# Reordering the attention value product around the last step of the block inverse in the mixer stage, with new PSUM banks for that step's result

A Trainium2 kernel in raw Bass, reviewed for correctness before it was run.

## The reference

~~~python
import math
import jax, jax.numpy as jnp
from jax import lax
import numpy as np
D_MODEL = 1024
BATCH = 1
SEQ = 2048
DEPTH = 1
PLE_DIM = 256
RWKV_HEADS = 8
RWKV_HEAD_DIM = 64
RWKV_WIDTH = RWKV_HEADS * RWKV_HEAD_DIM
DECAY_LORA = 64
AAA_LORA = 64
MV_LORA = 32
GATE_LORA = 128
LNX_EPS = 64e-5
SWA_Q_HEADS = 8
SWA_KV_HEADS = 2
SWA_HEAD_DIM = 64
SWA_GROUP = SWA_Q_HEADS // SWA_KV_HEADS
SWA_WIDTH = SWA_Q_HEADS * SWA_HEAD_DIM
SWA_KV_WIDTH = SWA_KV_HEADS * SWA_HEAD_DIM
WINDOW = 128
BLOCK = 128
ATTN_SCALE = 1.0 / math.sqrt(SWA_HEAD_DIM)
REL_BUCKETS = 32
REL_MAX_DIST = 128
MIX_WIDTH = RWKV_WIDTH + SWA_WIDTH
D_FF = 4 * D_MODEL
NORM_EPS = 1e-6
RWKV_COLS = 3 * RWKV_WIDTH + DECAY_LORA + AAA_LORA + GATE_LORA
SWA_COLS = SWA_WIDTH + 2 * SWA_KV_WIDTH
IN_COLS = RWKV_COLS + SWA_COLS
kernel_name = "hymba_rwkv7_swa_sink_hybrid"
def rms_norm(x, g):
    xf = x.astype(jnp.float32)
    y = xf * lax.rsqrt(jnp.mean(xf * xf, axis=-1, keepdims=True) + NORM_EPS)
    return (y * g.astype(jnp.float32)).astype(x.dtype)
def token_shift(z, mu):
    prev = jnp.concatenate([jnp.zeros_like(z[:, :1]), z[:, :-1]], axis=1)
    return z + (prev - z) * mu
def t5_causal_bucket(dist):
    max_exact = REL_BUCKETS // 2
    n = jnp.maximum(dist, 0)
    nf = jnp.maximum(n, 1).astype(jnp.float32)
    large = max_exact + (jnp.log(nf / max_exact) / math.log(REL_MAX_DIST / max_exact)
                         * (REL_BUCKETS - max_exact)).astype(jnp.int32)
    large = jnp.minimum(large, REL_BUCKETS - 1)
    return jnp.where(n < max_exact, n, large)
def rwkv7_scan(r, decay, k, v, kk, a):
    def step(state, inp):
        r_t, w_t, k_t, v_t, kk_t, a_t = inp
        sa = jnp.einsum('bhvk,bhk->bhv', state, -kk_t)
        state = (state * w_t[:, :, None, :]
                 + sa[..., None] * (kk_t * a_t)[:, :, None, :]
                 + v_t[..., None] * k_t[:, :, None, :])
        y = jnp.einsum('bhvk,bhk->bhv', state, r_t)
        return state, y
    B, S, H, N = r.shape
    xs = tuple(jnp.swapaxes(t, 0, 1) for t in (r, decay, k, v, kk, a))
    s0 = jnp.zeros((B, H, N, N), jnp.float32)
    _, y = lax.scan(step, s0, xs)
    return jnp.swapaxes(y, 0, 1)
def swa_sink_attention(q, k, v, sinks, rel_bias):
    B, S = q.shape[0], q.shape[1]
    nb = S // BLOCK
    f32 = jnp.float32
    qb = q.astype(f32).reshape(B, nb, BLOCK, SWA_KV_HEADS, SWA_GROUP, SWA_HEAD_DIM)
    kb = k.astype(f32).reshape(B, nb, BLOCK, SWA_KV_HEADS, SWA_HEAD_DIM)
    vb = v.astype(f32).reshape(B, nb, BLOCK, SWA_KV_HEADS, SWA_HEAD_DIM)
    def with_prev(t):
        prev = jnp.concatenate([jnp.zeros_like(t[:, :1]), t[:, :-1]], axis=1)
        return jnp.concatenate([prev, t], axis=2)
    kw, vw = with_prev(kb), with_prev(vb)
    qi = jnp.arange(BLOCK)[:, None] + BLOCK
    ki = jnp.arange(2 * BLOCK)[None, :]
    dist = qi - ki
    blk = jnp.arange(nb)[:, None, None]
    valid = (dist >= 0) & (dist < WINDOW) & (blk * BLOCK + ki[None] - BLOCK >= 0)
    bias = rel_bias.astype(f32)[t5_causal_bucket(dist)]
    bias = jnp.transpose(bias, (2, 0, 1)).reshape(SWA_KV_HEADS, SWA_GROUP, BLOCK, 2 * BLOCK)
    logits = jnp.einsum('bnqhgd,bnkhd->bnhgqk', qb, kw) * ATTN_SCALE + bias
    logits = jnp.where(valid[None, :, None, None], logits, -jnp.inf)
    sink = sinks.astype(f32).reshape(SWA_KV_HEADS, SWA_GROUP)[None, None, :, :, None, None]
    m = jnp.maximum(jnp.max(logits, axis=-1, keepdims=True), sink)
    e = jnp.exp(logits - m)
    probs = e / (jnp.sum(e, axis=-1, keepdims=True) + jnp.exp(sink - m))
    out = jnp.einsum('bnhgqk,bnkhd->bnqhgd', probs, vw)
    return out.reshape(B, S, SWA_WIDTH).astype(q.dtype)
def setup_inputs(seed: int = 0) -> dict:
    key = jax.random.key(seed)
    ks = iter(jax.random.split(key, 40))
    f32 = jnp.float32
    def nrm(shape, scale):
        return jax.random.normal(next(ks), shape, f32) * scale
    def gain(shape):
        return 1.0 + nrm(shape, 0.05)
    L, Lm1 = DEPTH, DEPTH - 1
    return {
        "x": nrm((BATCH, SEQ, D_MODEL), 1.0),
        "p": nrm((DEPTH, BATCH, SEQ, PLE_DIM), 1.0),
        "norm_mix_g": gain((L, D_MODEL)),
        "w_in": nrm((L, D_MODEL, IN_COLS), D_MODEL ** -0.5),
        "mu_shift": jax.random.uniform(next(ks), (L, RWKV_COLS), f32),
        "w0": jax.random.uniform(next(ks), (L, RWKV_WIDTH), f32, -5.0, 0.0),
        "w_up": nrm((L, DECAY_LORA, RWKV_WIDTH), 0.1),
        "a0": nrm((L, RWKV_WIDTH), 0.1),
        "a_up": nrm((L, AAA_LORA, RWKV_WIDTH), 0.5 * AAA_LORA ** -0.5),
        "g_up": nrm((L, GATE_LORA, RWKV_WIDTH), GATE_LORA ** -0.5),
        "vres_down": nrm((Lm1, D_MODEL, MV_LORA), D_MODEL ** -0.5),
        "mu_vres": jax.random.uniform(next(ks), (Lm1, MV_LORA), f32),
        "v0": 1.0 + nrm((Lm1, RWKV_WIDTH), 0.1),
        "vres_up": nrm((Lm1, MV_LORA, RWKV_WIDTH), 0.5 * MV_LORA ** -0.5),
        "k_k": 0.85 + nrm((L, RWKV_WIDTH), 0.05),
        "k_a": 1.0 + nrm((L, RWKV_WIDTH), 0.05),
        "r_k": nrm((L, RWKV_HEADS, RWKV_HEAD_DIM), 0.1),
        "lnx_g": gain((L, RWKV_WIDTH)),
        "lnx_b": nrm((L, RWKV_WIDTH), 0.01),
        "sinks": nrm((L, SWA_Q_HEADS), 1.0),
        "rel_bias": nrm((REL_BUCKETS, SWA_Q_HEADS), 0.5),
        "w_out": nrm((L, MIX_WIDTH, D_MODEL), MIX_WIDTH ** -0.5),
        "norm_mlp_g": gain((L, D_MODEL)),
        "w_ff_up": nrm((L, D_MODEL, D_FF), D_MODEL ** -0.5),
        "w_ff_down": nrm((L, D_FF, D_MODEL), D_FF ** -0.5),
        "ple_proj": nrm((L, PLE_DIM, D_MODEL), PLE_DIM ** -0.5),
        "ple_norm_g": gain((L, D_MODEL)),
        "ple_gate": nrm((L, D_MODEL, D_MODEL), D_MODEL ** -0.5),
        "final_norm_g": gain((D_MODEL,)),
    }
def reference(x, p, norm_mix_g, w_in, mu_shift, w0, w_up, a0, a_up, g_up,
              vres_down, mu_vres, v0, vres_up, k_k, k_a, r_k, lnx_g, lnx_b,
              sinks, rel_bias, w_out, norm_mlp_g, w_ff_up, w_ff_down,
              ple_proj, ple_norm_g, ple_gate, final_norm_g):
    f32 = jnp.float32
    B, S = x.shape[0], x.shape[1]
    H, N = RWKV_HEADS, RWKV_HEAD_DIM
    v_first = None
    for i in range(DEPTH):
        h = rms_norm(x, norm_mix_g[i])
        w_cols = w_in[i]
        if i > 0:
            w_cols = jnp.concatenate([w_cols, vres_down[i - 1]], axis=1)
        z = h @ w_cols
        zs = token_shift(z[..., :RWKV_COLS].astype(f32), mu_shift[i].astype(f32))
        o = np.cumsum([RWKV_WIDTH, RWKV_WIDTH, RWKV_WIDTH, DECAY_LORA, AAA_LORA])
        r, k, v = zs[..., :o[0]], zs[..., o[0]:o[1]], zs[..., o[1]:o[2]]
        xw, xa, xg = zs[..., o[2]:o[3]], zs[..., o[3]:o[4]], zs[..., o[4]:]
        w = -jax.nn.softplus(-(w0[i].astype(f32) + jnp.tanh(xw) @ w_up[i].astype(f32))) - 0.5
        decay = jnp.exp(-jnp.exp(w))
        if i == 0:
            v_first = v
        else:
            zv = token_shift(z[..., IN_COLS:].astype(f32), mu_vres[i - 1].astype(f32))
            v = v + (v_first - v) * jax.nn.sigmoid(v0[i - 1].astype(f32) + zv @ vres_up[i - 1].astype(f32))
        a = jax.nn.sigmoid(a0[i].astype(f32) + xa @ a_up[i].astype(f32))
        g = jax.nn.sigmoid(xg) @ g_up[i].astype(f32)
        kk = (k * k_k[i].astype(f32)).reshape(B, S, H, N)
        kk = kk / jnp.maximum(jnp.linalg.norm(kk, axis=-1, keepdims=True), 1e-12)
        k = k * (1.0 + (a - 1.0) * k_a[i].astype(f32))
        rh, kh, vh = r.reshape(B, S, H, N), k.reshape(B, S, H, N), v.reshape(B, S, H, N)
        y = rwkv7_scan(rh, decay.reshape(B, S, H, N), kh, vh, kk, a.reshape(B, S, H, N))
        ym = jnp.mean(y, axis=-1, keepdims=True)
        yv = jnp.mean(jnp.square(y - ym), axis=-1, keepdims=True)
        y = ((y - ym) * lax.rsqrt(yv + LNX_EPS)).reshape(B, S, RWKV_WIDTH)
        y = (y * lnx_g[i].astype(f32) + lnx_b[i].astype(f32)).reshape(B, S, H, N)
        y = y + jnp.sum(rh * kh * r_k[i].astype(f32), axis=-1, keepdims=True) * vh
        rwkv_out = (y.reshape(B, S, RWKV_WIDTH) * g).astype(x.dtype)
        zq = z[..., RWKV_COLS:RWKV_COLS + SWA_WIDTH].reshape(B, S, SWA_Q_HEADS, SWA_HEAD_DIM)
        zk = z[..., RWKV_COLS + SWA_WIDTH:RWKV_COLS + SWA_WIDTH + SWA_KV_WIDTH].reshape(B, S, SWA_KV_HEADS, SWA_HEAD_DIM)
        zvv = z[..., RWKV_COLS + SWA_WIDTH + SWA_KV_WIDTH:IN_COLS].reshape(B, S, SWA_KV_HEADS, SWA_HEAD_DIM)
        swa_out = swa_sink_attention(zq, zk, zvv, sinks[i], rel_bias)
        x = x + jnp.concatenate([rwkv_out, swa_out], axis=-1) @ w_out[i]
        u = rms_norm(x, norm_mlp_g[i])
        x = x + jnp.square(jax.nn.relu(u @ w_ff_up[i])) @ w_ff_down[i]
        e = rms_norm(p[i] @ ple_proj[i], ple_norm_g[i])
        x = x + e * jax.nn.sigmoid(x @ ple_gate[i])
    return rms_norm(x, final_norm_g)
_drawn_inputs = setup_inputs
def setup_inputs(seed=0):
    import zlib
    import numpy as np
    out = dict(_drawn_inputs(seed))
    spreads = {}
    factors = {'w_up': 3.183,
     'a0': 3.799,
     'k_k': 14.715,
     'k_a': 2.73,
     'lnx_g': 3.455,
     'lnx_b': 30.276,
     'sinks': 8.0,
     'ple_norm_g': 3.36,
     'rel_bias': 3.228}
    for name, (base, spread) in spreads.items():
        noise = np.random.default_rng([zlib.crc32(name.encode()), seed]).standard_normal(out[name].shape)
        drawn = base * np.exp(spread * noise) if base else spread * noise
        out[name] = __import__('jax').numpy.asarray(drawn.astype(out[name].dtype))
    for name, factor in factors.items():
        out[name] = (out[name] * factor).astype(out[name].dtype)
    return out
~~~

## The kernel before

This version passed the check below.

Parts that the change does not touch are left out, as marked.

~~~python
from contextlib import ExitStack
import numpy as np
import concourse.bass as bass
from concourse import mybir
F32 = mybir.dt.float32
F32R = mybir.dt.float32r
ALU = mybir.AluOpType
ACT = mybir.ActivationFunctionType
AX = mybir.AxisListType
P = 128
SEQ, D, PLE, FF = 2048, 1024, 256, 4096
DK = D // P
TILES = SEQ // P
HEADS, HD = 8, 64
RW = HEADS * HD
PAIRS = RW // P
RWT = 14
ZT = 20
CH = 64
BUCKETS = 32
PADC = P
DECAY = float(np.exp(-0.5))
NEG = -1e30
NORM_EPS, LNX_EPS = 1e-6, 64e-5
EXT = 3 * P
HG, HGD = 4, FF // 4
TBK = 512
BLOCKS = SEQ // TBK
TPB = TBK // P
SUB = 32
LEVELS = 5
SEEN = P // SUB + 1
KEYS = SEEN * SUB
PV = {}
# ... lines 35 to 39 left out
NPV = _at
CC = {}
# ... lines 42 to 46 left out
NCC = _at
def shape_constants():
# ... lines 49 to 62 left out
    put("chunk_start", np.tile(np.arange(P) % CH != 0, (P, 1)))
# ... lines 64 to 95 left out
NORM_PE = upto("turn", 4)
NORM_DVE = [f"{s}{j}" for j in range(TPB) for s in ("inv", "xn")] + upto("lo", DK)
NORM_ACT = [f"{s}{j}" for j in range(TPB) for s in ("ss", "rms")] + upto("hi", DK)
PROJ_PE = upto("z", ZT)
PROJ_ACT = upto("copy", ZT)
PROJ_DVE = [f"{s}{f}" for f in range(RWT) for s in ("first", "diff", "zs", "keep")]
MIX_PE = (["lora", "gate", "norm", "beta", "alpha", "kappa"] + upto("score", 4) + ["bonus", "av", "att0", "mz0", "mz1", "att1",
           "mz2", "mz3", "mz4", "q", "b", "pv", "uw",
           "sa0", "grow0", "sa1", "grow1", "y", "out"])
MIX_ACT = ["tanh", "sig_g", "kk_sq", "sw", "av", "p_inc", "p_inv", "p_exc", "gate", "beta_t", "avt",
# ... lines 106 to 109 left out
MIX_DVE = (["kk_raw", "cum", "ascale", "kk_max", "kk_inv", "cumx", "kmod", "kka", "v_t", "alpha", "beta", "rk", "kappa", "ends", "rho", "alpha_t", "kappa_t"]
           + upto("mask", 4) + ["init", "up0", "m0", "yb", "corner"] + logits_of(0) + level_of(1) + ["v_turn"] + level_of(2) + probs_of(0) + level_of(3) + logits_of(1)
           + level_of(4) + [f"z{LEVELS}", "inv_t", "inv", "xt64", "q"] + probs_of(1)
           + ["b", "wT", "sa0", "grow0", "state0", "sa1", "y_sum", "y_mean", "y", "y_sq", "grow1", "state1", "y_var", "y_inv", "y_norm", "rw", "rw_yb", "rw_gate"])
MIX_STEPS = 26
# ... lines 115 to 119 left out
FIN_PE = (each("out", 2, 4) + upto("turn", DK)
# ... lines 121 to 127 left out
FIN_ACT = (upto("ss0_", 4) + upto("ss1_", 3) + upto("hi", 4) + ["ss1_3"] + [f"hi{k}" for k in range(4, DK)] + ["rms", "inv_row"]
# ... lines 129 to 131 left out
FIN_DVE = (each("out_add", 2, 4) + upto("lo", 4) + ["ss"] + [f"lo{k}" for k in range(4, DK)] + ["inv"]
# ... lines 133 to 136 left out
END_ACT = upto("sum0_", 4) + ["sum1_0", "rms0"] + [f"{s}{j - (s == 'left')}" for j in range(1, 4) for s in ("sum1_", "rms", "left")] + ["left3"]
END_DVE = upto("gained", 4) + ["rest"] + [f"{s}{j}" for j in range(4) for s in ("inv", "right")]
LAST_ACT = upto("fss", 4) + upto("frms", 4)
LAST_DVE = [f"{s}{j}" for j in range(4) for s in ("finv", "fout")]
FIN_CHUNKS = 8 + HG * 16 + 2 + 8
BESIDE_PROJ = (4, 6, 6, 9, 9, 11, 13, 14, 15, 17, 19, 21, 22, 24, 25, 26, 27, 28, 30, 31, 32, 34, 35, 35, 37, 39, 39, 40, 40, 41, 42,
# ... lines 143 to 145 left out
BESIDE_FIN = (0, 2, 2, 3, 3, 6, 6, 8, 11, 13, 19, 23, 25, 27, 29, 30, 32, 33, 34, 35, 36, 37, 39, 39, 41, 41, 42, 42, 42, 46, 46,
# ... lines 147 to 173 left out
STAGES = {}
# ... lines 175 to 178 left out
def finish_layer(nc, x, p, mixT, out, params, consts, ple_g, final_g, w_out, w_up, w_down, w_ple, w_gate, first_block):
# ... lines 180 to 182 left out
    with ExitStack() as ctx:
        sb = lambda n, s, d=F32: ctx.enter_context(nc.sbuf_tensor(n, s, d))
        sem = lambda n: ctx.enter_context(nc.semaphore(n))
        ps = ctx.enter_context(nc.psum_tensor("ps", [P, 8, 512], F32))
# ... lines 187 to 216 left out
        small = sb("small", [P, 256])
        ax = small[:, :].rearrange("p (q t) -> p q t", q=HEADS)
        grow = small[:, :].rearrange("p (f v) -> p f v", f=PAIRS)
        beta_t, alpha_t, kappa_t, v_t = sb("beta_t", [P, RW]), sb("alpha_t", [P, RW]), sb("kappa_t", [P, RW]), sb("v_t", [P, RW])
# ... lines 221 to 225 left out
        ysum, yvar = sb("ysum", [P, HEADS]), sb("yvar", [P, HEADS])
        xx = work[:, SW, :].rearrange("p (o q t) -> p o q t", o=2, q=HEADS)
        avt, xt64 = work[:, CUM, :], work[:, PINV, :].rearrange("p (q t) -> p q t", q=HEADS)
        wT = four(KK)
        sa, y, ysq = work[:, AV, :], work[:, KM, :], work[:, T1, :]
# ... lines 231 to 239 left out
        half64 = lambda a: slice(a * HD, (a + 1) * HD)
        sub32 = lambda i: slice(i * SUB, (i + 1) * SUB)
        M0, M1, M2, M3 = 4, 5, 6, 7
        hT = ((h_hi, h_lo), (act_hi, act_lo))
        norm_bank = lambda b, k: 2 + k % 2 if b else k
# ... lines 245 to 267 left out
        CONSTS = 7
        proj_chunk = lambda b, f: b * ZT + f
        fin_chunk = lambda b, i: BLOCKS * ZT + b * FIN_CHUNKS + i
        LAST_CHUNK = fin_chunk(BLOCKS - 1, FIN_CHUNKS - 1)
# ... lines 272 to 291 left out
        with nc.Block() as block:
            @block.sync
            def _(sp):
# ... lines 295 to 312 left out
                def load_qkv(t):
# ... lines 314 to 320 left out
                    for i in range(P // SUB):
                        m0 = 0 if t else P // SUB - i
                        cols = slice(t * P + (i + m0) * SUB, t * P + (i + SEEN) * SUB)
                        sp.dma_start(v_raw[sub32(i), :, m0 * SUB:], zT[ZT - 1, :, cols].rearrange("(b d) t -> d b t", d=SUB)).then_inc(qkv_in, 16)
                def load_rw(t):
                    stored_z(t)
                    sp.dma_start(zs[:, :, :], zT[0:RWT, :, PADC + t * P:PADC + (t + 1) * P].rearrange(
                        "f p t -> p f t")).then_inc(rw_in, 16)
                def load_v(t):
                    stored_z(t)
                    for i in range(P // SUB):
                        cols = slice(PADC + t * P + i * SUB, PADC + t * P + (i + 1) * SUB)
                        sp.dma_start(kappa_t[sub32(i), :].rearrange("d (b t) -> d b t", t=SUB),
                                     zT[8:12, :, cols].rearrange("f (b d) t -> d (f b) t", d=SUB)).then_inc(v_in, 16)
                def load_h(b):
# ... lines 336 to 450 left out
            def _(pe):
                T = nc.tensor
# ... lines 453 to 478 left out
                def proj(b):
                    hi, lo = hT[b % 2]
                    for f in range(ZT):
# ... lines 482 to 486 left out
                        if b == 0 and f == 1:
                            pe.wait_ge(ext_in, 32)
                            pe.wait_ge(relb_one, 1)
                            T.matmul(ps[0:HEADS, M0, 0:EXT], relb, oneh, start=True, stop=True).then_inc(ext_ps, 1)
                        dst = ps[:, f % 2, :]
                        for k in range(DK):
# ... lines 493 to 507 left out
                def mix(t):
# ... lines 509 to 511 left out
                    def scores(r):
                        for j in (2 * r, 2 * r + 1):
                            for i in range(P // SUB):
                                for kv in range(2):
                                    rows = half64(kv)
                                    mm = T.matmul(ps[sub32(i), M1 + kv, (j % 2) * KEYS:(j % 2 + 1) * KEYS], qT[rows, j, sub32(i)],
                                                  kT[rows, i * SUB:i * SUB + KEYS], start=True, stop=True)
                        mm.then_inc(mix_pe.mark(f"att{r}"), 1)
                    def probs_by_values():
                        for m in range(SEEN):
                            for i in range(P // SUB):
                                for kv in range(2):
                                    mm = T.matmul(ps[half64(kv), M0 + i, 0:P], v_win[sub32(i), m, half64(kv)],
                                                  pt[sub32(i), kv, :, m * SUB:(m + 1) * SUB], start=(m == 0), stop=(m == SEEN - 1))
                        mm.then_inc(mix_pe.mark("pv"), 1)
                    def tokens_major(name, bank, src):
# ... lines 528 to 536 left out
                    for f in range(PAIRS):
                        T.matmul(ps[:, M3, f * P:(f + 1) * P], lora[0:HD, f * P:(f + 1) * P], zs[0:HD, 12, :], start=True, stop=True)
                        mm = T.matmul(ps[:, M0, f * P:(f + 1) * P], lora[HD:P, f * P:(f + 1) * P], zs[HD:P, 12, :], start=True, stop=True)
                    mm.then_inc(mix_pe.mark("lora"), 1)
                    for f in range(PAIRS):
                        mm = T.matmul(ps[:, M1, f * P:(f + 1) * P], gup[:, f * P:(f + 1) * P], zs[:, 13, :], start=True, stop=True)
                    mm.then_inc(mix_pe.mark("gate"), 1)
                    after(mix_act, "kk_sq")
# ... lines 545 to 552 left out
                    after(mix_dve, "beta")
                    tokens_major("beta", M1, four(AV))
                    tokens_major("alpha", M2, pp[:, 0, :, :])
                    after(mix_dve, "kappa")
# ... lines 557 to 564 left out
                    for g in range(2):
                        for f in (2 * g, 2 * g + 1):
                            for src, at in ((four(AV), 0), (four(KM), 2 * CH)):
                                for a in range(2):
                                    for c in range(2):
                                        at_f = (f % 2) * 4 * CH + at
                                        mm = T.matmul(ps[tok64(c), M0 + 2 * g + a, at_f:at_f + 2 * CH], src[half64(a), f, tok64(c)],
                                                      pp[half64(a), :, f, tok64(c)], start=True, stop=True)
                                    if f % 2 and at:
                                        mm.then_inc(mix_pe.mark(f"score{2 * g + a}"), 1)
                    yield
                    after(mix_dve, "mask0")
                    after(mix_dve, "mask1")
                    after(mix_dve, "mask2")
                    after(mix_dve, "mask3")
                    for n in range(2):
                        for a in range(2):
                            mm = T.matmul(ps[half64(a ^ n), M3 if n else M0, PAIRS * HD:], ones[half64(a), half64(a)],
                                          work[half64(a), KK, n * PAIRS * HD:(n + 1) * PAIRS * HD], start=True, stop=True)
                    mm.then_inc(mix_pe.mark("bonus"), 1)
                    for f, a, c in four_tiles:
                        h = 2 * f + a
                        mm = T.matmul(ps[held64(c, a), M3 if a else M0, f * HD:(f + 1) * HD], bm[tok64(c), h, 2, :],
                                      v_t[tok64(c), h * HD:(h + 1) * HD], start=True, stop=True)
                    mm.then_inc(mix_pe.mark("av"), 1)
                    pe.wait_ge(qkv_in, 16 * (2 + P // SUB) * (t + 1))
                    scores(0)
                    yield
                    for l in range(LEVELS):
                        after(mix_dve, f"m{l}" if l else "yb")
                        for q in range(HEADS):
                            for i in range(4):
                                mm = T.matmul(ps[sub32(i), M0, (l % 2) * 256 + q * SUB:(l % 2) * 256 + (q + 1) * SUB], ax[sub32(i), q, :],
                                              xx[sub32(i), 1, q, :], start=True, stop=True)
                        mm.then_inc(mix_pe.mark(f"mz{l}"), 1)
                        if l == 1:
                            after(mix_dve, "logit0")
                            scores(1)
                        yield
                    after(mix_dve, "inv")
                    for h in range(HEADS):
                        a, f = pair(h)
                        q = quad(f, a)
                        for c in range(2):
                            mm = T.matmul(ps[sub32(2 * c + 1), M0, q * SUB:(q + 1) * SUB], bm[sub32(2 * c), h, 0, SUB:], xx[sub32(2 * c), 0, q, :],
                                          start=True, stop=True)
                    mm.then_inc(mix_pe.mark("q"), 1)
                    yield
                    after(mix_dve, "q")
                    for q in range(HEADS):
                        for c in range(2):
                            mm = T.matmul(ps[sub32(2 * c), M0, 256 + q * SUB:256 + (q + 1) * SUB], ax[sub32(2 * c + 1), q, :], xx[sub32(2 * c + 1), 1, q, :],
                                          start=True, stop=True)
                    mm.then_inc(mix_pe.mark("b"), 1)
                    yield
                    after(mix_dve, "b")
                    after(mix_dve, "pt1")
                    probs_by_values()
                    yield
                    after(mix_dve, "xt64")
                    after(mix_act, "att")
                    for h in range(HEADS):
                        a, f = pair(h)
                        for c in range(2):
                            T.matmul(ps[half64(a), M0 + c, f * CH:(f + 1) * CH], alpha_t[tok64(c), h * HD:(h + 1) * HD],
                                     xt64[tok64(c), quad(f, a), :], start=True, stop=True)
                    for f, a, c in four_tiles:
                        h = 2 * f + a
                        mm = T.matmul(ps[held64(c, a), M2 + a, f * HD:(f + 1) * HD], xt64[tok64(c), quad(f, a), :],
                                      avt[tok64(c), h * HD:(h + 1) * HD], start=(f == 0), stop=False)
                    mm.then_inc(mix_pe.mark("uw"), 1)
                    yield
                    def state_grow(c):
                        for h in range(HEADS):
                            a, f = pair(h)
                            dst = ps[half64(a), M0 + c, f * HD:(f + 1) * HD]
                            mm = T.matmul(dst, beta_t[tok64(c), h * HD:(h + 1) * HD], sa[tok64(c), h * HD:(h + 1) * HD],
                                          start=False, stop=(f == PAIRS - 1))
                        mm.then_inc(mix_pe.mark(f"grow{c}"), 1)
                    after(mix_dve, "wT")
                    pe.wait_ge(set_up, 7)
                    if t:
                        pe.wait_ge(*mix_dve.done(t - 1, "state1"))
                    for h in range(HEADS):
                        a, f = pair(h)
                        mm = T.matmul(ps[held64(0, a), M2 + a, f * HD:(f + 1) * HD], wT[half64(a), f, tok64(0)], state[half64(a), 0, f, :],
                                      start=False, stop=(f == PAIRS - 1))
                    mm.then_inc(mix_pe.mark("sa0"), 1)
                    for h in range(HEADS):
                        a, f = pair(h)
                        for c in range(2):
                            T.matmul(ps[half64(a), M0 + c, f * HD:(f + 1) * HD], kappa_t[tok64(c), h * HD:(h + 1) * HD],
                                     v_t[tok64(c), h * HD:(h + 1) * HD], start=(f == 0), stop=False)
                    yield
                    after(mix_dve, "sa0")
                    state_grow(0)
                    yield
                    def into_y(f, a, c, stationary, moving, start, stop):
                        return T.matmul(ps[held64(c, a), M2 + a, (PAIRS + f) * HD:(PAIRS + f + 1) * HD], stationary, moving, start=start, stop=stop)
                    after(mix_dve, "state0")
# ... lines 665 to 685 left out
                    for f in range(PAIRS):
                        mm = T.transpose(ps[:, M0, f * P:(f + 1) * P], y[:, f * P:(f + 1) * P], ident)
                    mm.then_inc(mix_pe.mark("out"), 1)
                    yield
# ... lines 690 to 845 left out
            def _(act):
                S = nc.scalar
# ... lines 848 to 883 left out
                def bias_rows(f):
                    if f == 1:
                        act.wait_ge(ext_ps, 1)
                        S.activation(ext, ps[0:HEADS, M0, 0:EXT], ACT.Copy).then_inc(ext_sb, 1)
                        act.wait_ge(ext_sb, 1)
                        act.dma_start(bass.AP(skew, 0, [[P * EXT, HEADS], [1, EXT]]), ext).then_inc(row_st, 16)
# ... lines 890 to 893 left out
                    if f == 12:
                        act.wait_ge(skew_st, 16)
                        for i in range(P // SUB):
                            act.dma_start(bias[sub32(i), :, :], bass.AP(skew, P - 1, [[EXT - 1, SUB], [P * EXT, HEADS], [1, KEYS]])).then_inc(bias_in, 16)
                def proj(b):
                    for f in range(ZT):
# ... lines 900 to 926 left out
                def mix(t):
# ... lines 928 to 935 left out
                        o.then_inc(mix_act.mark(f"exp{r}"), 1)
                        S.activation(esink[:, :], gap[:, :], ACT.Exp).then_inc(mix_act.mark(f"esink{r}"), 1)
                    def copy(step, dst, src, made):
                        after(mix_pe, made)
                        S.activation(dst, src, ACT.Copy).then_inc(mix_act.mark(step), 1)
                    for step in range(MIX_STEPS):
                        if step == 0:
                            act.wait_ge(rw_in, 16 * (t + 1))
                            S.activation(zs[0:HD, 12, :], zs[0:HD, 12, :], ACT.Tanh).then_inc(mix_act.mark("tanh"), 1)
                            S.activation(zs[:, 13, :], zs[:, 13, :], ACT.Sigmoid).then_inc(mix_act.mark("sig_g"), 1)
                            after(mix_dve, "kk_raw")
                            S.activation(work[:, T1, :], work[:, KK, :], ACT.Square).then_inc(mix_act.mark("kk_sq"), 1)
                        if step == 1:
                            after(mix_pe, "lora")
                            for name, dst, bank, base in (("sw", SW, M3, "w0"), ("av", AV, M0, "a0")):
                                for f in range(PAIRS):
                                    o = S.activation(four(dst)[:, f, :], ps[:, bank, f * P:(f + 1) * P], ACT.Sigmoid, bias=col(base)[:, f:f + 1])
                                o.then_inc(mix_act.mark(name), 1)
                        if step == 3:
                            after(mix_dve, "cum")
                            S.activation(pp[:, 1, :, :], four(CUM), ACT.Exp, scale=-DECAY).then_inc(mix_act.mark("p_inc"), 1)
                            S.activation(four(PINV), four(CUM), ACT.Exp, scale=DECAY).then_inc(mix_act.mark("p_inv"), 1)
                            after(mix_dve, "cumx")
                            if t:
                                act.wait_ge(att_stored, 16 * t)
                            S.activation(pp[:, 0, :, :], four(SW), ACT.Exp, scale=-DECAY).then_inc(mix_act.mark("p_exc"), 1)
                            if t:
                                act.wait_ge(*mix_dve.done(t - 1, "rw_gate"))
                            copy("gate", gate[:, :, :], ps[:, M1, :].rearrange("p (f t) -> p f t", f=PAIRS), "gate")
                        if step == 5:
                            copy("beta_t", beta_t[:, :], ps[:, M1, :], "beta")
                        if step == 8:
                            after(mix_pe, "av")
                            of_head = avt.rearrange("p (f a v) -> p a f v", a=2, v=HD)
                            S.activation(of_head[:, 0], ps[:, M0, 0:PAIRS * HD].rearrange("p (f v) -> p f v", f=PAIRS), ACT.Copy)
                            for c in range(2):
                                o = S.activation(of_head[tok64(c), 1], ps[held64(c, 1), M3, 0:PAIRS * HD].rearrange("p (f v) -> p f v", f=PAIRS), ACT.Copy)
                            o.then_inc(mix_act.mark("avt"), 1)
                        if step in (9, 12):
                            exps(step // 12)
                        if step == 16:
                            copy("att", attT.rearrange("p j (i t) -> p i j t", i=P // SUB),
                                 ps[:, M0:M0 + P // SUB, 0:P].rearrange("p i (j t) -> p i j t", j=PAIRS), "pv")
                        if step == 22:
                            after(mix_dve, "y_var")
                            S.activation(yvar[:, :], yvar[:, :], ACT.Sqrt, scale=1.0 / HD, bias=lnx_eps[:, 0:1]).then_inc(mix_act.mark("y_rms"), 1)
                        yield
                def fin(b):
                    done = lambda marks, step: act.wait_ge(*marks.done(b, step))
                    at = 0
                    def chunk(freed=None):
                        nonlocal at
                        high(fin_chunk(b, at) + 1, freed)
                        at += 1
                    def sums(n, j):
                        done(fin_dve, f"out_add{n}_{j}")
                        if n or j:
                            done(fin_act, f"ss{(4 * n + j - 1) // 4}_{(j - 1) % 4}")
                        S.activation(tmp[:, 0, :], xr[:, j, n * 512:(n + 1) * 512], ACT.Square, accum_out=stat[:, 4 + n, j:j + 1]).then_inc(
                            fin_act.mark(f"ss{n}_{j}"), 1)
                    for i in range(8):
                        chunk()
                        yield
                        if b and i in (1, 2):
                            last_sums(b - 1, i - 1)
                        if i in (4, 5):
                            if b == 0:
                                for s in range(2):
                                    act.wait_ge(z_stored[s], 16 * (ZT // 2) * BLOCKS)
                            for j in (2 * i - 8, 2 * i - 7):
                                sums(0, j)
                        if i == 7:
                            for j in range(3):
                                sums(1, j)
                        yield
                    for r in range(4):
                        if r == 2:
                            sums(1, 3)
                        if r == 3:
                            chunk(fin_pe.done(b, "out1_3"))
                        for k in (2 * r, 2 * r + 1):
# ... lines 1017 to 1135 left out
            def _(dve):
                V = nc.vector
# ... lines 1138 to 1197 left out
                def mix(t):
# ... lines 1199 to 1206 left out
                    def logits(n):
                        after(mix_pe, f"att{n}")
                        for kv in range(2):
                            hs = slice(4 * kv + 2 * n, 4 * kv + 2 * n + 2)
                            o = V.scalar_tensor_tensor(logit[:, 2 * kv:2 * kv + 2, :].rearrange("p h t -> p (h t)"), ps[:, M1 + kv, 0:2 * KEYS], HD ** -0.5,
                                                       bias[:, hs, :].rearrange("p h t -> p (h t)"), ALU.mult, ALU.add)
                        if t == 0:
                            o.then_inc(set_up, 1)
                            dve.wait_ge(set_up, 8 + n)
                            for i in range(P // SUB):
                                before = logit[sub32(i), :, 0:P - i * SUB]
                                o = V.tensor_scalar(before, before, NEG, None, ALU.add)
                        o.then_inc(mix_dve.mark(f"logit{n}"), 1)
# ... lines 1220 to 1244 left out
                    def chunk_of_state(c):
                        after(mix_pe, f"grow{c}")
                        V.tensor_tensor(grow, ps[:, M0 + c, 0:PAIRS * HD].rearrange("p (f v) -> p f v", f=PAIRS), state[:, c, :, :],
                                        ALU.add).then_inc(mix_dve.mark(f"grow{c}"), 1)
                        own(f"grow{c}")
# ... lines 1250 to 1254 left out
                    for step in range(MIX_STEPS):
# ... lines 1256 to 1304 left out
                        if step == 7:
                            for n in range(4):
                                after(mix_pe, f"score{n}")
                                h0 = 4 * (n // 2) + n % 2
                                V.tensor_tensor(bm[:, h0:h0 + 3:2, :, :].rearrange("p h a t -> p h (a t)"),
                                                ps[:, M0 + n, :].rearrange("p (h x) -> p h x", h=2),
                                                cst("score_mask").unsqueeze(1).broadcast_to([P, 2, 4 * CH]), ALU.mult).then_inc(mix_dve.mark(f"mask{n}"), 1)
                        if step == 8:
                            own("mask3")
                            own("kk_inv")
                            for i in range(4):
                                at = (i % 2) * SUB
                                o = V.tensor_tensor(xx[sub32(i), 1, :, :].rearrange("p (a f) t -> p f a t", a=2),
                                                    bm[sub32(i), :, 0, at:at + SUB].rearrange("p (f a) t -> p f a t", a=2),
                                                    over(knorm[sub32(i), :], SUB).rearrange("p (f a) t -> p f a t", a=2), ALU.mult)
                            o.then_inc(mix_dve.mark("init"), 1)
                        if 8 <= step < 8 + LEVELS:
                            l = step - 8
                            if l:
                                after(mix_pe, f"mz{l - 1}")
                                V.tensor_tensor(xx[:, 1, :, :], ps[:, M0, ((l - 1) % 2) * 256:((l - 1) % 2) * 256 + 256].rearrange("p (q t) -> p q t", q=HEADS), xx[:, 1, :, :],
                                                ALU.add).then_inc(mix_dve.mark(f"z{l}"), 1)
                            own(f"z{l}" if l else "init")
                            V.tensor_tensor(xx[:, 0, :, :], xx[:, 1, :, :],
                                            cst("level_mask")[:, l * SUB:(l + 1) * SUB].unsqueeze(1).broadcast_to([P, HEADS, SUB]),
                                            ALU.mult).then_inc(mix_dve.mark(f"up{l}"), 1)
                            own(f"up{l}")
                            V.transpose(ax.rearrange("p q t -> p (q t)"), xx[:, 0, :, :].rearrange("p q t -> p (q t)")).then_inc(mix_dve.mark(f"m{l}"), 1)
                        if step == 8:
                            after(mix_pe, "bonus")
                            after(mix_act, "avt")
                            if t:
                                dve.wait_ge(*mix_dve.done(t - 1, "rw_gate"))
                            bonus = lambda rows, n: ps[rows, M3 if n else M0, PAIRS * HD:].rearrange("p (f t) -> p f t", t=P)
                            V.tensor_tensor(yb[:, 0:2, :], bonus(slice(0, P), 0), v[:, 0:2, :], ALU.mult)
                            for a in range(2):
# ... lines 1341 to 1343 left out
                            V.tensor_tensor(bm[:, :, 0, SUB:], bm[:, :, 0, SUB:], over(knorm[:, :], SUB), ALU.mult).then_inc(mix_dve.mark("corner"), 1)
                            logits(0)
                        if step == 9:
                            dve.wait_ge(qkv_in, 16 * (2 + P // SUB) * (t + 1))
                            if t:
                                dve.wait_ge(*mix_pe.done(t - 1, "pv"))
                            V.transpose(v_win[:, :, :].rearrange("p m (b d) -> p m b d", d=SUB), v_raw[:, :, :].rearrange("p b (m t) -> p m b t", t=SUB)).then_inc(
                                mix_dve.mark("v_turn"), 1)
                        if step == 10:
                            probabilities(0)
                        if step == 11:
                            own("pt0")
                            logits(1)
                        if step == 8 + LEVELS:
                            after(mix_pe, f"mz{LEVELS - 1}")
                            V.tensor_tensor(xx[:, 1, :, :], ps[:, M0, 0:256].rearrange("p (q t) -> p q t", q=HEADS), xx[:, 1, :, :],
                                            ALU.add).then_inc(mix_dve.mark(f"z{LEVELS}"), 1)
                            own(f"z{LEVELS}")
                            V.tensor_tensor(xx[:, 1, :, :], xx[:, 1, :, :], cst("ident32").unsqueeze(1).broadcast_to([P, HEADS, SUB]), ALU.add).then_inc(
                                mix_dve.mark("inv_t"), 1)
                            own("inv_t")
                            V.transpose(xx[:, 0, :, :].rearrange("p q t -> p (q t)"), xx[:, 1, :, :].rearrange("p q t -> p (q t)")).then_inc(
                                mix_dve.mark("inv"), 1)
                            own("inv_t")
                            V.tensor_tensor(xt64.rearrange("p q (h t) -> p q h t", h=2), xx[:, 1, :, :].unsqueeze(2).broadcast_to([P, HEADS, 2, SUB]),
                                            cst("half_sel").rearrange("p (h t) -> p h t", h=2).unsqueeze(1).broadcast_to([P, HEADS, 2, SUB]),
                                            ALU.mult).then_inc(mix_dve.mark("xt64"), 1)
                        if step == 14:
                            after(mix_pe, "q")
                            for c in range(2):
                                rows = sub32(2 * c + 1)
                                o = V.tensor_copy(ax[rows, :, :], ps[rows, M0, 0:256].rearrange("p (q t) -> p q t", q=HEADS))
                            o.then_inc(mix_dve.mark("q"), 1)
                        if step == 14:
                            probabilities(1)
                        if step == 15:
                            after(mix_pe, "b")
                            own("xt64")
                            for c in range(2):
                                rows = sub32(2 * c)
                                o = V.tensor_copy(xt64[rows, :, SUB:], ps[rows, M0, 256:512].rearrange("p (q t) -> p q t", q=HEADS))
                            o.then_inc(mix_dve.mark("b"), 1)
                        if step == 17:
                            after(mix_pe, "uw")
                            V.tensor_copy(wT.rearrange("p f (c t) -> p c f t", c=2),
                                          ps[:, M0:M0 + 2, 0:256].rearrange("p c (f t) -> p c f t", f=PAIRS)).then_inc(mix_dve.mark("wT"), 1)
                        if step == 18:
                            chunk_of_sa(0)
                        if step == 19:
                            chunk_of_state(0)
                        if step == 20:
                            chunk_of_sa(1)
                        if step == 21:
                            after(mix_pe, "y")
                            V.tensor_reduce(ysum[:, :].rearrange("p (f a) -> p f a", a=2), y_ps, AX.X, ALU.add).then_inc(mix_dve.mark("y_sum"), 1)
                            own("y_sum")
                            V.tensor_scalar(ysum[:, :], ysum[:, :], 1.0 / HD, None, ALU.mult).then_inc(mix_dve.mark("y_mean"), 1)
                            own("y_mean")
                            of_head = lambda rows, a: (ps[rows, M2 + a, PAIRS * HD:].rearrange("p (f v) -> p f v", f=PAIRS),
                                                       over(ysum[rows, :].rearrange("p (f a) -> p a f", a=2)[:, a], HD))
                            y_head = y.rearrange("p (f a v) -> p a f v", a=2, v=HD)
                            V.tensor_tensor(y_head[:, 0], *of_head(slice(0, P), 0), ALU.subtract)
                            for c in range(2):
                                o = V.tensor_tensor(y_head[tok64(c), 1], *of_head(held64(c, 1), 1), ALU.subtract)
                            o.then_inc(mix_dve.mark("y"), 1)
                            own("y")
                            V.tensor_tensor(ysq, y, y, ALU.mult).then_inc(mix_dve.mark("y_sq"), 1)
                            chunk_of_state(1)
                        if step == 22:
                            own("y_sq")
                            V.tensor_reduce(yvar[:, :], ysq.rearrange("p (h v) -> p h v", h=HEADS), AX.X, ALU.add).then_inc(mix_dve.mark("y_var"), 1)
                        if step == 23:
                            after(mix_act, "y_rms")
                            V.reciprocal(yvar[:, :], yvar[:, :]).then_inc(mix_dve.mark("y_inv"), 1)
                            own("y_inv")
                            V.tensor_tensor(y3, y3, over(yvar[:, :], HD), ALU.mult).then_inc(mix_dve.mark("y_norm"), 1)
                        if step == 24:
                            after(mix_pe, "out")
                            dve.wait_ge(rw_stored, 16 * t) if t else None
                            for f in range(PAIRS):
                                o = V.tensor_scalar(rw[:, f, :], ps[:, M0, f * P:(f + 1) * P], ln[:, 0, f:f + 1], ln[:, 1, f:f + 1], ALU.mult, ALU.add)
                            o.then_inc(mix_dve.mark("rw"), 1)
                            own("rw")
# ... lines 1427 to 1555 left out
def pack(inputs):
# ... lines 1557 to 1559 left out
    cols = np.concatenate([np.arange(RWT * P), RWT * P + q, np.arange((RWT + PAIRS) * P, ZT * P)])
    rows = np.concatenate([np.arange(RW), RW + q])
    chunks = lambda w, n, c, k: np.asarray(w).reshape(c, k, P, n, -1).transpose(3, 0, 2, 1, 4).reshape(n * c, P, k, -1)
    up = f("w_ff_up")[0]
    down = f("w_ff_down")[0]
    a = {
# ... lines 1566 to 1573 left out
        "w_in": chunks(f("w_in")[0][:, cols], ZT // 2, 1, DK),
        "w_out": chunks(f("w_out")[0][rows], 2, 2, 4),
        "w_ff_up": chunks(up, 2 * HG, 2, 4),
        "w_ff_down": np.concatenate([chunks(down[g * HGD:(g + 1) * HGD], 2, 2, 4) for g in range(HG)], 0),
# ... lines 1578 to 1581 left out
def build(nc, t, out):
    zT = nc.dram_tensor("zT", [ZT, P, PADC + SEQ], F32, kind="Internal")
    mixT = nc.dram_tensor("mixT", [2 * PAIRS, P, SEQ], F32, kind="Internal")
    skew = nc.dram_tensor("skew", [HEADS * P * EXT + P], F32, kind="Internal")
    norm_and_project(nc, t["x"], t["w_in"], t["params"], t["consts"], zT, t["onehot"], t["rel_bias"], skew)
    with ExitStack() as ctx:
        first_block = (ctx.enter_context(nc.sbuf_tensor("wraw_f", [P, 2, 4, 512], F32)),
                       ctx.enter_context(nc.sbuf_tensor("stage_f", [P, 4, D], F32)),
                       [ctx.enter_context(nc.semaphore(f"raw_in{s}_f")) for s in range(2)],
                       ctx.enter_context(nc.semaphore("first_mix_in_f")))
# ... lines 1592 to 1595 left out
def kernel(**inputs):
# ... lines 1597 to 1600 left out
    t = {k[3:]: nc.dram_tensor(k, v.shape, mybir.dt.from_np(v.dtype), kind="ExternalInput").ap() for k, v in arrays.items()}
    out = nc.dram_tensor("out_y", (SEQ, D), F32, kind="ExternalOutput").ap()
# ... lines 1603 to 1606 left out
~~~

## The change

The change shortens the per-tile critical path of `mix(t)`. The corner product of the 64-wide inverse (`b`) moves out of bank `M0` into the bank that matches its 32-row strip, `M1` for rows 32–63 and `M3` for rows 96–127. `probs_by_values()` can then follow on the tensor engine without first waiting for the vector engine to evacuate `b`. The scalar engine copies the attention output one step earlier, and `uw` still waits for both `b` and `att`.

~~~diff
--- before.py
+++ after.py
@@ -610,19 +610,18 @@
                                           start=True, stop=True)
                     mm.then_inc(mix_pe.mark("q"), 1)
                     yield
                     after(mix_dve, "q")
+                    after(mix_dve, "pt1")
                     for q in range(HEADS):
                         for c in range(2):
-                            mm = T.matmul(ps[sub32(2 * c), M0, 256 + q * SUB:256 + (q + 1) * SUB], ax[sub32(2 * c + 1), q, :], xx[sub32(2 * c + 1), 1, q, :],
+                            mm = T.matmul(ps[sub32(2 * c), M1 + 2 * c, 256 + q * SUB:256 + (q + 1) * SUB], ax[sub32(2 * c + 1), q, :], xx[sub32(2 * c + 1), 1, q, :],
                                           start=True, stop=True)
                     mm.then_inc(mix_pe.mark("b"), 1)
+                    probs_by_values()
+                    yield
                     yield
                     after(mix_dve, "b")
-                    after(mix_dve, "pt1")
-                    probs_by_values()
-                    yield
-                    after(mix_dve, "xt64")
                     after(mix_act, "att")
                     for h in range(HEADS):
                         a, f = pair(h)
                         for c in range(2):
@@ -972,9 +971,9 @@
                                 o = S.activation(of_head[tok64(c), 1], ps[held64(c, 1), M3, 0:PAIRS * HD].rearrange("p (f v) -> p f v", f=PAIRS), ACT.Copy)
                             o.then_inc(mix_act.mark("avt"), 1)
                         if step in (9, 12):
                             exps(step // 12)
-                        if step == 16:
+                        if step == 15:
                             copy("att", attT.rearrange("p j (i t) -> p i j t", i=P // SUB),
                                  ps[:, M0:M0 + P // SUB, 0:P].rearrange("p i (j t) -> p i j t", j=PAIRS), "pv")
                         if step == 22:
                             after(mix_dve, "y_var")
@@ -1380,9 +1379,9 @@
                             after(mix_pe, "b")
                             own("xt64")
                             for c in range(2):
                                 rows = sub32(2 * c)
-                                o = V.tensor_copy(xt64[rows, :, SUB:], ps[rows, M0, 256:512].rearrange("p (q t) -> p q t", q=HEADS))
+                                o = V.tensor_copy(xt64[rows, :, SUB:], ps[rows, M1 + 2 * c, 256:512].rearrange("p (q t) -> p q t", q=HEADS))
                             o.then_inc(mix_dve.mark("b"), 1)
                         if step == 17:
                             after(mix_pe, "uw")
                             V.tensor_copy(wT.rearrange("p f (c t) -> p c f t", c=2),
~~~

## The check

The check is the build for the chip, then a run in the instruction-level simulator with its race detector on. The run must end, and the outputs must be finite and agree with the reference within bounds. The ways it can end:

A. it passes
B. a data race: two accesses to the same memory (SBUF, PSUM or DRAM) that nothing orders, a PSUM bank conflict among them
C. a semaphore race: a wait that different increments can meet, or an increment or clear that is not ordered with a wait and can change what the wait sees
D. deadlock or hang: instructions wait on each other for ever, whether the build finds the cycle, the simulator stops, or the run times out
E. NaN or inf turns up in an output or on the way
F. wrong values: finite, but they differ from the reference by more than the check allows
G. a read of memory that was never written or still holds another tile's data, or an access out of bounds
H. the build refuses the kernel: no space, an operand or instruction that the hardware rules do not allow, or a check of the builder such as low-precision accumulation
I. the chip stops the program with an error

## The review, before the run

**PE order and marks.** PE still emits `q`, `b`, `pv`, `uw`, as `MIX_PE` lists them. One increment stays on the last matmul of each group. The yield count is unchanged: one `yield` moved, none was added overall. Safe.

**Deadlock.** PE `b` waits for DVE `q` and `pt1`, both from DVE step 14. DVE `b` in step 15 waits for PE `b`. ACT `att` in step 15 waits for `pv`. `uw` waits for DVE `b` and ACT `att`. No wait points backwards, so there is no cycle.

**Dropped `after(mix_dve, "xt64")`.** DVE step 15 runs `own("xt64")` before its copies, and `uw` waits for DVE `b`. Covered.

**Old contents of M1 and M3 before `b`.** `logits(1)` reads `ps[:, M1 + kv, 0:2 * KEYS]`, which is columns 0–319 and overlaps 256–511. It precedes `pt1`, and `after(mix_dve, "pt1")` now stands before `b`. The readers of M3 (`avt`, the bonus product) finished before `yb`, which `mz0` waited for. Safe.

**Shapes and strips.** Eight blocks of 32 columns fill 256:512. Outputs are rows 0–31 of M1 and 64–95 of M3, and the DVE copy uses the same addresses. Row strip 1 writes M1 and strip 3 writes M3, as `pv` does with `M0 + i`. Different row strips of PE therefore do not meet in one bank.

**Written-bits.** The `start=(m == 0)` of `pv` clears bits over M1 and M3, including columns 256–511. It does not clear data, and `b` is a single start/stop matmul. The values survive.

**`attT`, `pt`, `v_win`.** Their producers and cross-tile waits are unchanged. `att` still follows `pv`, and the store wait in step 3 still stands.

**Evacuation of `b` against `pv`: the least trusted place.** After the increment for `b`, PE goes straight into `probs_by_values()`. That writes `ps[half64(kv), M0 + i, 0:P]` for i = 0..3 and both kv, 40 matmuls over all four banks and all 128 partitions.

The same increment releases the DVE copy `V.tensor_copy(xt64[rows, :, SUB:], ps[rows, M1 + 2 * c, 256:512]...)`. The collisions are:

- c = 0: DVE reads bank 5, partitions 0–31. PE with i = 1, kv = 0 writes bank 5, partitions 0–63.
- c = 1: DVE reads bank 7, partitions 64–95. PE with i = 3, kv = 1 writes bank 7, partitions 64–127.

Columns 256–511 and 0–127 are disjoint, so no byte is shared. Bank and quadrant are the same, and no wait orders the two. The old code had `after(mix_dve, "b")` before `probs_by_values()`. The new code puts it after, before `uw`.

The Trainium skill's PSUM page says two engines on one bank and quadrant at once raise a collision, even at different columns. The overlap is practically certain. DVE has finished `pt1` by then and is waiting on PE `b`, while PE starts `pv` at once and visits banks 5 and 7 in each of its five `m` passes.

There is a second unordered pair. The ACT `att` copy reads M0..M3 after `pv` alone, with no wait on DVE `b`. ACT and DVE may therefore read M1 or M3 together.

Elsewhere the visible code keeps engines on separate banks. `mask{n}` reads one bank while PE fills the next, and `grow{c}` uses `M0 + c`. The `yb` reads of M0 and M3 wait for `avt`, while `scores(0)` runs in M1 and M2. That the earlier version passes is therefore no evidence that the detector tolerates such overlap.

**Numerics.** Same operands, same accumulation. If the detector counted only shared bytes, the results should be right.

Chances: A 10%, B 84%, C 1%, D 1%, E 0.5%, F 1.5%, G 0.5%, H 0.5%, I 1%.

Forecast: B

## The result

The version failed with a data race.

~~~text
PsumBankConflict: PSUM bank conflict (core 0): DVE READ(ps) and the earlier PE WRITE(ps) both use PSUM bank 5, partitions 0-31, and nothing orders them: the earlier instruction is PE instruction #1168 and engine DVE is only synchronized with PE instructions through #1157. Two engines may not access one 2048-byte PSUM bank within the same 32-partition quadrant at the same time, reads included and whether or not their bytes overlap (here partitions 0-63 on PE and 0-31 on DVE): the bank is one single-ported RAM per partition and the hardware does not arbitrate. On trn2 the NEFF runs to completion and NRT reports TRAINIUM_NC_ERROR_TYPE_PSUM_COLLISION (NRT_EXEC_COMPLETED_WITH_ERR, code 1004), a colliding read can return corrupted data and a colliding Activation or DVE write is mostly dropped; measured for every pairing of a PE write, an Activation read or write and a DVE read or write in one block, clean across quadrants and across banks. Order the two with a semaphore wait, or put them on different banks. (neuron-cc's scheduler fences such pairs, in a pass concourse does not run; Tile serializes the accesses to each PSUM bank.)
Prior Instruction I-2958 :  PE Matmult out=[dt.float32@ps_set+2560:[[4096, 64], [1, 128]]] in=[dt.float32@work_set+116896:[[3584, 32], [160, 4], [1, 32]], dt.float32@v_win_set+20608:[[640, 32], [1, 64]]] start_tensor_calc=False stop_tensor_calc=False tile_size=(32, 64) tile_position=(32, 0) 
Current Instruction I-24999 : DVE TensorCopy wait:S[mix_dve]>=57 out=[dt.float32@work_set+1056:[[3584, 32], [64, 8], [1, 32]]] in=[dt.float32@ps_set+2816:[[4096, 32], [1, 256]]] 
~~~

## The repair

A later version passed the same check. Against the failing version:

~~~diff
--- before.py
+++ after.py
@@ -967,18 +967,19 @@
                             after(mix_pe, "av")
                             of_head = avt.rearrange("p (f a v) -> p a f v", a=2, v=HD)
                             S.activation(of_head[:, 0], ps[:, M0, 0:PAIRS * HD].rearrange("p (f v) -> p f v", f=PAIRS), ACT.Copy)
                             for c in range(2):
                                 o = S.activation(of_head[tok64(c), 1], ps[held64(c, 1), M3, 0:PAIRS * HD].rearrange("p (f v) -> p f v", f=PAIRS), ACT.Copy)
                             o.then_inc(mix_act.mark("avt"), 1)
                         if step in (9, 12):
                             exps(step // 12)
                         if step == 15:
+                            after(mix_dve, "b")
                             copy("att", attT.rearrange("p j (i t) -> p i j t", i=P // SUB),
                                  ps[:, M0:M0 + P // SUB, 0:P].rearrange("p i (j t) -> p i j t", j=PAIRS), "pv")
                         if step == 22:
                             after(mix_dve, "y_var")
                             S.activation(yvar[:, :], yvar[:, :], ACT.Sqrt, scale=1.0 / HD, bias=lnx_eps[:, 0:1]).then_inc(mix_act.mark("y_rms"), 1)
                         yield
                 def fin(b):
                     done = lambda marks, step: act.wait_ge(*marks.done(b, step))
                     at = 0
@@ -1370,19 +1371,19 @@
                         if step == 14:
                             after(mix_pe, "q")
                             for c in range(2):
                                 rows = sub32(2 * c + 1)
                                 o = V.tensor_copy(ax[rows, :, :], ps[rows, M0, 0:256].rearrange("p (q t) -> p q t", q=HEADS))
                             o.then_inc(mix_dve.mark("q"), 1)
                         if step == 14:
                             probabilities(1)
                         if step == 15:
-                            after(mix_pe, "b")
+                            after(mix_pe, "pv")
                             own("xt64")
                             for c in range(2):
                                 rows = sub32(2 * c)
                                 o = V.tensor_copy(xt64[rows, :, SUB:], ps[rows, M1 + 2 * c, 256:512].rearrange("p (q t) -> p q t", q=HEADS))
                             o.then_inc(mix_dve.mark("b"), 1)
                         if step == 17:
                             after(mix_pe, "uw")
                             V.tensor_copy(wT.rearrange("p f (c t) -> p c f t", c=2),
                                           ps[:, M0:M0 + 2, 0:256].rearrange("p c (f t) -> p c f t", f=PAIRS)).then_inc(mix_dve.mark("wT"), 1)
~~~

## Which parts matter

Each of these was run through the same check:

- only the part of the repair at lines 976 to 976 (from `copy("att", attT.rearrange("p j (i t) -> p i j t", i=P // SUB),`) of the failing version: failed with a data race, as before
- only the part of the repair at lines 1379 to 1379 (from `after(mix_pe, "b")`) of the failing version: failed with a data race ("PsumBankConflict: PSUM bank conflict (core 0): DVE READ(ps) and the earlier Activation READ(ps) both use PSUM bank 5, partitions 0-31, and nothing orders them: the earlier instruction is Activation instruction #159 and engine DVE is only synchronized with Activation instructions through #158. Two engines may not access one 2048-byte PSUM bank within the same 32-partition quadrant at the same time, reads included and whether or not their bytes overlap (here partitions 0-127 on Activation and 0-31 on DVE): the bank is one single-ported RAM per partition an")

## Why

**The fault.** In the old code PE waited with `after(mix_dve, "b")` before calling `probs_by_values()`. That one wait ordered two pairs:

- DVE had finished copying `b` out of PSUM before any `pv` matmul wrote.
- The ACT `att` copy, which waits for `pv`, therefore also came after the DVE copy.

The change moves `b` to `ps[sub32(2 * c), M1 + 2 * c, 256 + q * SUB:...]`, calls `probs_by_values()` right behind it, and puts `after(mix_dve, "b")` only before `uw`. The DVE copy in step 15 still waits with `after(mix_pe, "b")`. After the mark for `b`, PE can write while DVE reads, and no wait stands between them.

**How the message comes about.** `M1` is 5.

- The DVE read starts at `ps_set+2816`, which is 5·512 + 256: bank 5, column 256. It covers 32 partitions, 0–31, so it is the copy with c = 0.
- The PE write starts at `ps_set+2560`, which is 5·512: bank 5, column 0. It covers 64 partitions. `tile_position=(32, 0)` means row strip i = 1, with output half kv = 0.
- The stationary operand `v_win_set+20608` is 32·640 + 128, so m = 1. That agrees with start and stop both False.
- In the loops m, i, kv this is the 11th `pv` matmul (8 + 2 + 1). DVE is synchronized with PE through #1157, and 1157 + 11 = 1168, the number reported. So #1157 fits the last `b` matmul, exactly what `after(mix_pe, "b")` buys.

The columns are disjoint (0–127 against 256–511), but bank and quadrant are the same. By the code, c = 1 meets PE in the same way in bank 7, partitions 64–95. The run stopped before reporting that.

**The repair.** Two added or changed lines matter, and the runs of parts show that both are needed.

- `after(mix_pe, "pv")` in DVE step 15 puts the copy behind every `pv` matmul. It also covers `b`, whose mark comes earlier from the same engine. With this line alone the PE pair is gone, but the check then reports DVE READ against Activation READ in bank 5, partitions 0–31.
- `after(mix_dve, "b")` before the ACT `att` copy orders that second pair. Both engines now start after `pv`. The ACT copy reads `ps[:, M0:M0 + P // SUB, 0:P]` on partitions 0–127 of all four banks, including the two that DVE reads. With this line alone the run failed as before, since PE and DVE were still unordered.

Together they are a cure, because both of these pairs are ordered by real waits. The new chain is PE `pv`, DVE `b`, ACT `att`, PE `uw`, with no cycle, and the repaired version passed. The new banks, the earlier ACT step and PE's unbroken run from `b` into `pv` are all kept.

**Not settled.** The runs do not show whether the repaired order is faster than the old one. Letting ACT go first and DVE wait for `att` instead is not run. The tile index of the reported trip is not printed. If the marks count on from tile to tile, as `mix_dve.done(t - 1, "state1")` suggests, the wait `S[mix_dve]>=57` belongs to the first tile, since one tile makes more than 57 `mix_dve` marks; the code that counts them is left out.

## On a chip

Yes, it can do harm if the accesses overlap in time: the Trainium skill's PSUM page reports that a PE write or an ACT read against a DVE read in one bank and quadrant raises `PSUM_COLLISION`, ends the run with status 1004 and mostly gives the colliding reader wrong data, even at disjoint columns. Here that could corrupt the corner of `xt64`, and with the second pair `attT` too. That these particular instructions overlap on a chip is not shown.

## The review in hindsight

The review was right in letter and place. The step that decided it was to ask what the increment for `b` releases, and to find that it freed the DVE copy while PE went on into the same banks: "PE with i = 1, kv = 0 writes bank 5, partitions 0–63" is the very instruction kind the tool named. It then judged by bank and quadrant instead of stopping at the disjoint columns.

It also named the second pair, "The ACT `att` copy reads M0..M3 after `pv` alone, with no wait on DVE `b`". The run with only the DVE line repaired reported exactly that.

One sentence went further than its evidence: "The overlap is practically certain". The schedule that interleaves other work with the steps of `mix(t)` is among the lines left out, so timing could not be known. The verdict did not need it, because the check objects to missing order.

## What to carry to other kernels

When a wait is moved later to let an engine run ahead, list every pair the old wait ordered, including those ordered only through a third engine; here one wait had kept both PE and ACT away from a DVE read. Compare PSUM accesses by bank and 32-partition quadrant, reads against reads included, since disjoint columns do not separate two engines. After adding one wait, check the remaining pairs again: each half of this repair alone still failed.
